# A change to a kernel

A Trainium2 kernel in Tile. Each change is traced through the code before it is run; then its result is given, and at the end why.

## The reference

~~~python
import math
import jax, jax.numpy as jnp
from jax import lax
import numpy as np
D_MODEL = 4096
BATCH = 1
SEQ = 256
DEPTH = 1
N_MIXERS = 2
N_HEADS = 32
HEAD_DIM = D_MODEL // N_HEADS
ATT_WIDTH = N_HEADS * HEAD_DIM
CONV_WIDTH = D_MODEL
CONV_GROUPS = 32
CONV_K = 3
Q_BLOCK = 128
RMS_EPS = 1e-6
kernel_name = "hybrid_stickbreak_shortconv_trunk"
def rms_norm(x, g):
    xf = x.astype(jnp.float32)
    y = xf * lax.rsqrt(jnp.mean(xf * xf, axis=-1, keepdims=True) + RMS_EPS)
    return (y * g.astype(jnp.float32)).astype(x.dtype)
def stick_breaking_attention(q, k, v):
    b, h, s, dh = q.shape
    nb = s // Q_BLOCK
    scale = 1.0 / math.sqrt(dh)
    q_blocks = q.reshape(b, h, nb, Q_BLOCK, dh).transpose(2, 0, 1, 3, 4)
    s_pos = jnp.arange(s)
    def one_block(args):
        blk, qb = args
        t_pos = blk * Q_BLOCK + jnp.arange(Q_BLOCK)
        causal = s_pos[None, :] < t_pos[:, None]
        z = jnp.einsum('bhqd,bhkd->bhqk', qb, k,
                       preferred_element_type=jnp.float32) * scale
        log_fail = jnp.where(causal, jax.nn.log_sigmoid(-z), 0.0)
        suffix = lax.cumsum(log_fail, axis=3, reverse=True) - log_fail
        log_a = jax.nn.log_sigmoid(z) + suffix
        a = jnp.where(causal, jnp.exp(jnp.where(causal, log_a, 0.0)), 0.0)
        return jnp.einsum('bhqk,bhkd->bhqd', a.astype(v.dtype), v)
    out = lax.map(one_block, (jnp.arange(nb), q_blocks))
    return out.transpose(1, 2, 0, 3, 4).reshape(b, h, s, dh)
def attn_branch(xn, w_in, w_out):
    b, s, _ = xn.shape
    proj = xn @ w_in
    q, k, v, g = jnp.split(proj, 4, axis=-1)
    to_heads = lambda t: t.reshape(b, s, N_HEADS, HEAD_DIM).transpose(0, 2, 1, 3)
    o = stick_breaking_attention(to_heads(q), to_heads(k), to_heads(v))
    o = o.transpose(0, 2, 1, 3).reshape(b, s, ATT_WIDTH)
    return (o * jax.nn.silu(g)) @ w_out
def causal_depthwise_conv(u, w):
    c = u.shape[-1]
    return lax.conv_general_dilated(
        u, w.astype(u.dtype)[:, None, :], window_strides=(1,),
        padding=((CONV_K - 1, 0),), dimension_numbers=('NWC', 'WIO', 'NWC'),
        feature_group_count=c)
def conv_branch(xn, w_in, conv_w, w_out):
    proj = xn @ w_in
    gb, gc, u, g = jnp.split(proj, 4, axis=-1)
    y = gb * causal_depthwise_conv(gc * u, conv_w)
    return (y * jax.nn.silu(g)) @ w_out
def setup_inputs(seed: int = 0) -> dict:
    key = jax.random.key(seed)
    ks = jax.random.split(key, 10)
    f32 = jnp.float32
    nrm = lambda k, shape, fan_in: jax.random.normal(k, shape, f32) * (fan_in ** -0.5)
    gain = lambda k: 1.0 + 0.02 * jax.random.normal(k, (D_MODEL,), f32)
    return {
        "x": jax.random.normal(ks[0], (BATCH, SEQ, D_MODEL), f32),
        "norm_attn": gain(ks[1]),
        "w_in_attn": nrm(ks[2], (D_MODEL, 4 * ATT_WIDTH), D_MODEL),
        "w_out_attn": nrm(ks[3], (ATT_WIDTH, D_MODEL), ATT_WIDTH),
        "norm_conv": gain(ks[4]),
        "w_in_conv": nrm(ks[5], (D_MODEL, 4 * CONV_WIDTH), D_MODEL),
        "conv_w": nrm(ks[6], (CONV_K, CONV_WIDTH), CONV_K),
        "w_out_conv": nrm(ks[7], (CONV_WIDTH, D_MODEL), CONV_WIDTH),
        "final_norm": gain(ks[8]),
    }
def reference(x, norm_attn, w_in_attn, w_out_attn, norm_conv, w_in_conv, conv_w,
              w_out_conv, final_norm):
    h = x
    for i in range(DEPTH):
        if i % N_MIXERS == 0:
            h = h + attn_branch(rms_norm(h, norm_attn), w_in_attn, w_out_attn)
        else:
            h = h + conv_branch(rms_norm(h, norm_conv), w_in_conv, conv_w, w_out_conv)
    return rms_norm(h, final_norm)
_drawn_inputs = setup_inputs
def setup_inputs(seed=0):
    import zlib
    import numpy as np
    out = dict(_drawn_inputs(seed))
    spreads = {}
    factors = {'norm_attn': 4.925, 'final_norm': 2.829}
    for name, (base, spread) in spreads.items():
        noise = np.random.default_rng([zlib.crc32(name.encode()), seed]).standard_normal(out[name].shape)
        drawn = base * np.exp(spread * noise) if base else spread * noise
        out[name] = __import__('jax').numpy.asarray(drawn.astype(out[name].dtype))
    for name, factor in factors.items():
        out[name] = (out[name] * factor).astype(out[name].dtype)
    return out
~~~

## The kernel

This version passes the check below. Parts that the changes do not touch are left out, as marked.

~~~python
import heapq
import math
from contextlib import ExitStack
import concourse.bass as bass
import concourse.tile as tile
from concourse import mybir
from concourse._compat import with_exitstack
from concourse.masks import make_identity
F32 = mybir.dt.float32
F32R = mybir.dt.float32r
BF16 = mybir.dt.bfloat16
AF = mybir.ActivationFunctionType
ALU = mybir.AluOpType
AX = mybir.AxisListType
PSUM = bass.MemoryType.PSUM
DRAM = bass.MemoryType.DRAM
P = 128
S = 256
D = 4096
H = 32
NT = S // P
KC = D // P
CW = 256
HG = CW // P
NB = D // CW
W = 2 * CW
NJ = D // W
KT = 4
NS = KC // KT
HALF = KT // 2
FINE = KC // HALF
EPS = 1e-6
WARM = 10
SEVEN_IN, MIX_IN = (1,3,5,6),(0,2,4,7)
SEVEN_AFTER, MIX_AFTER = (1, 3, 6), (0, 2, 5)
RAW_BUFS = 9
PAIRS, LOWS = 6, 5
KEPT = 6
# ... lines 39 to 46 stand in the diff
GATE_AT = 4
HEAD_SOON, GATE_SOON = 10.0, 12.0
SPREAD = (8, 1.2)
HEADS_AHEAD = 2
HEADS_LATER = 15
AHEAD, SUMS_AHEAD = 0.0, 6.0
PIPE = 1
T3_LEAD = 500
FOURTH_IN, FOURTH_OUT = (5, 6), (1,)
FOURTH_AHEAD = 10.0
RAW_LEAD = 1000
EARLY = 2.5
TEN_WAIT = 1000
LAST_WAIT = 1000
QK_LEAD = 1500
CAST_AHEAD = 6.0
# ... lines 63 to 69 stand in the diff
AWAY, PLACE_H = (0, 1, 2), (0, 1, 0, 1, 0, 2)
EVICT = 0
PLAIN = {"C11": 1, "C21": 4, "C12": 7, "C22": 6}
PLAIN_FORMS = ("A11", "A21", "A12", "A22")
EIGHT_FORMS = PLAIN_FORMS + ("D1", "D2")
SEVEN_FORMS = ("A11", "S3", "A12", "A22", "S1", "S4", "S2")
PLACES = {f: k for forms in (SEVEN_FORMS, EIGHT_FORMS) for k, f in enumerate(forms)}
def fine(steps):
    return tuple(HALF * s + j for s in steps for j in range(HALF))
SEVEN = fine(SEVEN_IN) + tuple(HALF * s for s in MIX_IN)
SEVEN_OUT = fine(SEVEN_AFTER) + tuple(HALF * s for s in MIX_AFTER)
def part(t, k, *prods):
    return (t, k), HALF, tuple((b, f, j, j) for j in range(HALF) for b, f in prods)
# ... lines 83 to 97 left out
MIXED_PARTS = (
# ... lines 99 to 101 left out
    ((1, 0), 2, ((5, "A21", 1, 1), (3, "D1", 1, 1), (7, "S3", 0, 0))),
    ((0, 0), 2, ((6, "S2", 0, 0), (4, "A22", 0, 1))),
    ((1, 1), 1, ((5, "S1", 0, 0),)),
)
MIXED_ROLES, CLOSING_ROLES = "abcdef", CLOSING
CLOSING_PARTS = tuple(MIXED_PARTS[MIXED_ROLES.index(r)] for r in CLOSING_ROLES)
def plain_parts(banks):
    return tuple(
        part(t, k, (banks[f"C1{t + 1}"], f"A1{k + 1}"), (banks[f"C2{t + 1}"], f"A2{k + 1}"))
        for t in range(2)
# ... lines 112 to 120 stand in the diff
    return 98 + n / 1.2
def tensor_ns(n):
    return 226.4 * n / 512
class Plan:
    TAIL = {"tensor": 190, "vector": 114, "scalar": 125, "gpsimd": 50, "sync": 50}
    LEAD = 0
    class Engine:
        def __init__(self, tc, engine):
            self.tc, self.engine = tc, engine
        def __getattr__(self, name):
# ... lines 131 to 146 left out
    def run(self, until=math.inf):
        while self.events and self.events[0][0] <= until:
            self.now, _, f, args = heapq.heappop(self.events)
# ... lines 150 to 152 left out
        assert not self.asleep, list(self.asleep)
        assert not any(r[2] for r in self.rings.values()), [n for n, r in self.rings.items() if r[2]]
    def start(self, work):
        self.later(self.now, self.step, work)
# ... lines 157 to 160 left out
    def tell(self, name):
        assert name not in self.told, name
        self.told[name] = self.now
        for f in self.asleep.pop(name, ()):
            f()
    def until(self, *names, lead=0):
        def request(go):
            missing = [n for n in names if n not in self.told]
            if missing:
                self.asleep.setdefault(missing[0], []).append(lambda: request(go))
            else:
                self.later(max([self.now] + [self.told[n] + lead for n in names]), go)
        return request
    def ring(self, name, places):
        self.rings[name] = [places, 0, []]
    def take(self, *names, first=False):
        def request(go, k=0):
            if k == len(names):
                self.later(self.now, go)
                return
            ring = self.rings[names[k]]
            if ring[1] < ring[0]:
                ring[1] += 1
                request(go, k + 1)
            else:
                ring[2].insert(0 if first else len(ring[2]), lambda: request(go, k + 1))
        return request
    def give(self, *names):
        for name in names:
            ring = self.rings[name]
            assert ring[1], name
            if ring[2]:
                ring[2].pop(0)()
            else:
                ring[1] -= 1
    def work(self, engine, cost, emit, key=None, after=None, hold=True, moves=(), wait=0, tail=None):
# ... lines 197 to 201 left out
        def ready(go):
            self.serial += 1
            item = (self.here if key is None else key, self.serial, cost, emit, after, go, hold, moves, tail)
# ... lines 205 to 208 left out
    def pour(self):
        heads = [q[0] for q in self.queues if q]
        if heads:
            rounds = (self.now - self.poured) / sum(h[1] for h in heads)
# ... lines 213 to 219 left out
    def next_landing(self):
        self.pours += 1
        heads = [q[0] for q in self.queues if q]
        if heads:
            rounds = max(min(h[0] for h in heads), 0.0)
            self.later(self.now + rounds * sum(h[1] for h in heads), self.landing, self.pours)
    def landing(self, pour):
# ... lines 227 to 229 left out
        for which, q in enumerate(self.queues):
# ... lines 231 to 233 left out
    def turn(self, engine):
        if self.free[engine] > self.now or not self.waiting[engine]:
            return
        _, _, cost, emit, after, go, hold, moves, tail = heapq.heappop(self.waiting[engine])
# ... lines 238 to 241 left out
        if moves:
            left = [len(moves)]
            def landed():
                left[0] -= 1
                if not left[0]:
                    if after:
                        after()
                    if hold:
                        go()
            which = engine == "gpsimd"
            for k, (packets, ns) in enumerate(moves):
                self.later(self.now + cost * k / len(moves) + self.BEFORE[which], self.arrive, which, [packets, ns, landed])
        elif after:
            self.later(seen, after)
        if not (moves and hold):
            self.later(seen if hold else end, go)
# ... lines 258 to 269 left out
):
    nc = Plan(tc)
    scale = 1.0 / math.sqrt(P)
    cp = ctx.enter_context(tc.tile_pool(name="const", bufs=1))
    wp = ctx.enter_context(tc.tile_pool(name="weights", bufs=1))
# ... lines 275 to 277 left out
    att = ctx.enter_context(tc.tile_pool(name="att", bufs=1, space=PSUM))
    rooms = ExitStack()
    ap = rooms.enter_context(tc.tile_pool(name="attention", bufs=1))
    ep = None
    tc.nc.scalar.preload_act_table_set("natural_log_exp_and_others")
    def minus(out_, full, part):
        nc.vector.tensor_tensor(out=out_, in0=full, in1=part.bitcast(F32), op=ALU.subtract)
    units = []
    for u in range(NB):
        cols = ((u, NB + u), (2 * NB + u, 3 * NB + u))
        units.append(("plain" if u < 1 else "mixed", w_in, cols))
    OUT0 = len(units)
    wide = lambda c: (2 * c, 2 * c + 1)
    for c in range(0, NJ, 2):
        units.append(("first" if c == 0 else "mixed", w_out, (wide(c), wide(c + 1))))
    LAST = len(units) - 1
    def steps_of(u):
        return LAST_STEPS if u == LAST else OUT0_STEPS if u == OUT0 else range(NS)
# ... lines 296 to 298 left out
        return SEVEN_AFTER, () if u == OUT0 else MIX_AFTER
    parts, quads = [], []
    for u, (kind, w, cols) in enumerate(units):
        sevens, mixes = sevens_of(u)
        last_seven = max((at_ for at_, s in enumerate(steps_of(u)) if s in sevens or s in mixes), default=-1)
        for at_, s in enumerate(steps_of(u)):
            quads.append(tuple((w, c, s) for c in cols))
            if kind == "plain":
                which = PLAIN_PARTS
# ... lines 308 to 314 stand in the diff
                    dict(u=u, s=s, i=i, tile=(len(quads) - 1, *tile_), prods=prods, quad=len(quads) - 1,
                         size=size, seven=which in (SEVEN_PARTS, MIXED_PARTS, CLOSING_PARTS),
                         mixed=which in (MIXED_PARTS, CLOSING_PARTS),
                         role=(CLOSING_ROLES if which is CLOSING_PARTS else "abcdefg")[i] if i < 7 else "",
                         late=at_ < last_seven)
                )
    if PIPE:
        late, turn = [], []
        for k, p in enumerate(parts):
            if p["seven"] and p["i"] > LATE_FROM and p["late"]:
                late.append(p)
                continue
            turn.append(p)
            if late and p["quad"] != late[0]["quad"] and (p["i"] == LATE_BEHIND if p["seven"] else p["i"] == 0):
                now = [q for q in late if q["quad"] < p["quad"]]
                turn += now
                late = [q for q in late if q not in now]
        assert not late and len(turn) == len(parts)
        parts = turn
# ... lines 334 to 352 stand in the diff
        place_of.setdefault((p["u"], s), g * PRODUCT)
        left["step", p["u"], s] = left.get(("step", p["u"], s), 0) + 1
        left["part", n] = left.get(("part", n), 0) + 1
    place_of[LAST + 1, 0] = len(order) * PRODUCT
    def place_at(u, s):
        u, s = u + int(s // FINE), s % FINE
        a = place_of[u, int(s)]
        b = place_of.get((u, int(s) + 1), place_of.get((u + 1, 0), a))
        return a + (b - a) * (s - int(s))
# ... lines 362 to 364 left out
    def dve(emit, n, key=None, **kw):
        n = n if isinstance(n, tuple) else (n,)
        cost = sum(vector_ns(m) for m in n) + 122 * (len(n) - 1)
        return nc.work("vector", cost, emit, soon() if key is None else key, **kw)
    def act(emit, n, key=None, **kw):
        n = n if isinstance(n, tuple) else (n,)
        cost = sum(scalar_ns(m) for m in n) + 100 * (len(n) - 1)
        return nc.work("scalar", cost, emit, soon() if key is None else key, **kw)
    def ten(emit, cost, last=False):
        return nc.work("tensor", cost, emit, nc.here - 1e4, wait=LAST_WAIT if last else TEN_WAIT)
    def moved(engine, emit, sizes, key, after=None, hold=False, adds=False, run=2048):
# ... lines 376 to 380 left out
        return nc.work(engine, issue * len(sizes), emit, key, after=after, hold=hold, moves=moves)
# ... lines 382 to 384 left out
    for name, places in (
        ("raw", RAW_BUFS), ("w", PAIRS), ("low", LOWS), ("gh", 3), ("one", 1), ("two", 1),
        ("qkh", 1), ("f", 1), ("att", 1), ("heads", 1),
# ... lines 388 to 390 left out
    raw, wh, wl = {}, {}, {}
    lows_left, tile_left = {}, {}
    quad_parts = {}
    for n, p in enumerate(parts):
        quad_parts.setdefault(p["quad"], []).append(n)
        tile_left[p["tile"]] = tile_left.get(p["tile"], 0) + 1
    def load():
        seven = [parts[quad_parts[q][0]]["seven"] for q in range(len(quads))]
        tiles = []
        for q in range(len(quads)):
            turn = ((1, 0), (0, 0), (0, 1), (1, 1)) if seven[q] else ((0, 0), (0, 1), (1, 0), (1, 1))
            for k, tile_ in enumerate(turn):
                tiles.append((4 * q + k - (EARLY if seven[q] and not k else 0), q, *tile_))
        begin = []
        for _, q, t, k in sorted(tiles):
            if 1 < q < NS:
                yield nc.until(("used", 0, max(HALF * q - LOAD_AHEAD, 0)))
            yield nc.take("raw")
            raw[q, t, k] = wp.tile([P, HG, HALF, CW], F32, tag="raw", name=f"raw{q}_{t}{k}", bufs=RAW_BUFS)
            if seven[q] and (t, k) == (1, 0):
                nc.start(add_block(q))
            if q == 0:
                begin.append((t, k))
                whole = slice(0, 1) if len(begin) == 1 else slice(0, HALF)
                nc.start(iter([fill(0, t, k, whole, *(("raw", 0, t, k, j) for j in range(whole.stop)))]))
                if len(begin) == 4:
                    t, k = begin[0]
                    nc.start(iter([fill(0, t, k, slice(1, HALF), *(("raw", 0, t, k, j) for j in range(1, HALF)))]))
            else:
                yield fill(q, t, k, slice(0, HALF), ("raw", q, t, k))
        nc.tell("loaded")
    def fill(q, t, k, at_, *names):
        w, blocks, s = quads[q][t]
        r = raw[q, t, k]
        key = first[quad_parts[q][0]] + t if q else place_of[0, at_.start] + 2 * t + k
        def both():
            for i, c in enumerate(blocks):
                nc.sync.dma_start(r[:, i, at_, :], w[c, s][:, HALF * k + at_.start : HALF * k + at_.stop, :])
        return moved(
            "sync", both, [CW * (at_.stop - at_.start)] * HG, key,
            after=lambda: [nc.tell(name) for name in names],
        )
    def add_block(q):
# ... lines 434 to 436 left out
        n = 1 if parts[quad_parts[q][0]]["mixed"] else HALF
        def both():
            b, c = blocks
            nc.gpsimd.dma_start(
                r[:, :, 0:n, :], w[b : c + 1 : c - b, s, :, HALF : HALF + n, :].rearrange("i p k n -> p i k n"),
                accum_op=ALU.add,
            )
        yield moved(
            "gpsimd", both, [n * CW * HG], first[quad_parts[q][0]] - 2e4, after=lambda: nc.tell(("T3", q)), adds=True,
# ... lines 446 to 451 left out
    def low_done(n):
        lows_left[n] -= 1
        if not lows_left[n]:
            nc.tell(("lows", n))
            tile_done(*parts[n]["tile"])
    def sums(q):
        a, b, c, d, e, f, *g = sorted(quad_parts[q], key=lambda n: parts[n]["role"])
        mixed = parts[a]["mixed"]
        fourth = not mixed and parts[a]["s"] in (FOURTH_IN if parts[a]["u"] < OUT0 else FOURTH_OUT)
        near, far = (0, 0), (1, 0)
        for tile_ in (near, far, (0, 1), (1, 1)):
            tile_left[(q, *tile_)] += 1
        def add(to, other, n, op=ALU.add, place=0):
            x, y, z = raw[(q, *to)], raw[(q, *near)], raw[(q, *other)]
            if mixed:
                x, y, z = x[:, :, place, :], y[:, :, 0, :], z[:, :, 0, :]
            return dve(
                lambda: nc.vector.tensor_tensor(out=x, in0=y, in1=z, op=op), W if mixed else HALF * W,
                first[n] - (FOURTH_AHEAD if fourth and op == ALU.subtract else SUMS_AHEAD) * 1e3,
            )
        yield nc.until(("T3", q), lead=T3_LEAD)
        yield nc.until(("lows", a))
        yield add(near, far, e, ALU.subtract)
        tile_done(q, *far)
        def second():
# ... lines 477 to 480 left out
        def moved_third():
            yield nc.until(("lows", b))
            x, y = raw[(q, 0, 1)], raw[(q, *near)]
            yield moved(
                "gpsimd", lambda: nc.gpsimd.dma_start(x, y, accum_op=ALU.add), [HALF * W], first[g[0]] - 2e4,
                after=lambda: nc.tell(("T4", q)), adds=True, run=4096,
# ... lines 487 to 509 left out
    def cast(n, c, there):
        yield nc.until(*there, lead=RAW_LEAD if there[0][0] == "raw" else 0)
        h, full = halves(wh, n, c)
        yield act(lambda: nc.scalar.copy(h, full), (c.stop - c.start) * W, key_of(n, c) - CAST_AHEAD * 1e3)
        nc.tell(("cast", n, c.start))
    def halves(tiles, n, c):
        full = raw[parts[n]["tile"]][:, :, c, :].rearrange("p i c n -> p c i n")
# ... lines 517 to 521 left out
    def low(n, c):
        yield nc.until(("cast", n, c.start), *((FIRST[min(n + 3 * c.start, 2)],) if parts[n]["quad"] == 0 else ()))
        h, full = halves(wh, n, c)
        l, _ = halves(wl, n, c)
# ... lines 526 to 532 left out
    def split():
        for n, p in enumerate(parts):
# ... lines 535 to 538 left out
            wh[n] = wp.tile([P, HALF, W], F32R, tag="wh", name=f"wh{n}", bufs=PAIRS)
# ... lines 540 to 552 left out
    def low_ring(n):
        return "low" if n < n_parts - max(KEPT - LOWS, 0) else "raw"
    def split_low():
        for n in range(n_parts):
            yield nc.take(low_ring(n))
            yield nc.until(("cast", n, 0))
            bufs = LOWS if low_ring(n) == "low" else RAW_BUFS
            wl[n] = wp.tile([P, HALF, W], F32R, tag={"low": "wl"}.get(low_ring(n), "raw"), name=f"wl{n}", bufs=bufs)
# ... lines 561 to 570 left out
    def both_parts(i, to, f, key):
        h, l = (t[:, to, :] for t in forms[i])
        n = (to.stop - to.start) * P
        yield act(lambda: nc.scalar.copy(h, f), n, key - 1e3)
        yield dve(lambda: minus(l, f, h), n, key)
    def sums_of(i, y, what, key):
        tt = nc.vector.tensor_tensor
        if i not in (SEVEN_OUT if what == "p" else SEVEN):
            y4 = y.rearrange("p (a b) c -> p a b c", a=HALF)
# ... lines 580 to 582 left out
            yield from both_parts(i, slice(4, 6), y4[:, :, 0, :], key)
        else:
            def four():
# ... lines 586 to 588 left out
                tt(out=y[:, 2, :], in0=y[:, 2, :], in1=y[:, 3, :], op=ALU.add)
            yield dve(four, (P, P, P, P), key)
            yield from both_parts(i, slice(4, 7), y[:, 1:4, :], key)
# ... lines 592 to 594 left out
            yield from both_parts(i, slice(1, 2), y[:, 0:1, :], key)
        nc.tell(("form", what, i))
    def blocks_of(i):
        key = place_of[0, i] - FORM_LEAD
        tag = ("one", "two", "qkh", "gh")[i % 4]
        yield nc.take(tag)
        pool, bufs = (wp, 3) if tag == "gh" else (ap, 1)
        y = pool.tile([P, HALF, S], F32, tag=tag, name=f"xs{i}", bufs=bufs)
# ... lines 603 to 606 left out
        s, j = divmod(i, HALF)
        gain = lambda c: gcol[:, s * KT + HALF * c + j : s * KT + HALF * c + j + 1]
        if i:
            yield moved("sync", lambda: nc.sync.dma_start(y, xT[s][:, j:KT:HALF, :]), [HALF * S], key - 1 if i > 1 else 2.5,
                        hold=True)
            def scaled():
                for c in range(HALF):
                    nc.scalar.activation(y[:, c, :], y[:, c, :], AF.Copy, scale=gain(c))
                nc.scalar.copy(h[:, 0:4, :], y4)
            yield act(scaled, (S, S, 2 * S), key - 2e3)
            yield dve(lambda: minus(l[:, 0:4, :], y4, h[:, 0:4, :]), 2 * S, key)
        else:
            for k in range(HALF):
                yield moved("scalar", lambda: nc.scalar.dma_start(y[:, k, :], xT[s][:, HALF * k + j, :]), [S], key - 1,
                            hold=k == 1, after=k == 0 and (lambda: nc.tell("x0")) or None)
                if k == 0:
                    yield moved("scalar", lambda: nc.scalar.dma_start(gcol, gain_in), [KC], key - 1,
                                after=lambda: nc.tell("gain"))
            for c in range(HALF):
                hc, lc = (t[:, 2 * c : 2 * c + 2, :].rearrange("p a b -> p (a b)") for t in (h, l))
                at_ = key + 2 * c * PRODUCT
                yield dve(
                    lambda: nc.vector.tensor_scalar(
                        out=hc, in0=y[:, c, :], scalar1=gain(c), scalar2=None, op0=ALU.mult
                    ),
                    S, at_ - 10,
# ... lines 633 to 635 left out
                yield dve(
                    lambda: nc.vector.scalar_tensor_tensor(
                        out=lc, in0=y[:, c, :], scalar=gain(c), in1=hc.bitcast(F32), op0=ALU.mult, op1=ALU.subtract
                    ),
                    S, at_ + 1,
# ... lines 641 to 644 left out
        if not i:
            yield nc.until(*(("low", n, 1) for n in range(4)))
            def scaled():
                for c in range(HALF):
                    nc.scalar.activation(y[:, c, :], y[:, c, :], AF.Copy, scale=gain(c))
            yield act(scaled, (S, S), later)
        yield from sums_of(i, y4, "n", later)
# ... lines 652 to 657 left out
    nc.start(nc.take("gh") for _ in range(1))
# ... lines 659 to 662 left out
    nc.vector.memset(idle, 0.0)
    warm = att.tile([P, W], F32, tag="att", name="warm")
    for _ in range(WARM):
        nc.tensor.matmul(warm, idle[:, 0:P], idle, start=True, stop=True)
    ident = ap.tile([P, P], F32, name="ident")
    make_identity(tc.nc, ident)
    tri_f = wp.tile([P, P], F32, tag="gh", name="tri_f", bufs=3)
    nc.gpsimd.memset(tri_f, -1.0)
    nc.gpsimd.affine_select(
        out=tri_f, in_=tri_f, compare_op=ALU.is_ge, fill=0.0, base=0, pattern=[[-1, P]], channel_multiplier=1,
# ... lines 673 to 680 stand in the diff
    NQ = NJ
    ssq_x = cp.tile([P, NT, NQ], F32, name="ssq_x")
    rs = {}
    def x_stats():
        for i in range(NT * NQ):
            t, q = divmod(i, NQ)
            w = D // NQ
            yield nc.until(("used", 0, STATS[0] + i * STATS[1] // 16))
            if i >= 8:
                yield nc.until(("stat", i - 8))
            nc.start(x_stat(i, t, q, w))
    def x_stat(i, t, q, w):
        xr = sp.tile([P, w], F32, tag=f"x{'hl'[i % 2]}{FINE - 4 + i % 8 // 2}", name=f"xr{i}")
        yield moved(
            "sync", lambda: nc.sync.dma_start(xr, x[t * P : (t + 1) * P, q * w : (q + 1) * w]), [w], soon(), hold=True
        )
        yield act(lambda: nc.scalar.activation(xr, xr, AF.Square, accum_out=ssq_x[:, t, q : q + 1]), w)
        nc.tell(("stat", i))
    def x_factor():
        yield nc.until(*(("stat", i) for i in range(NT * NQ)))
        tot = cp.tile([P, NT], F32, name="ssq_xt")
        def total():
            nc.vector.reduce_sum(tot, ssq_x, axis=AX.X)
            nc.vector.tensor_scalar(out=tot, in0=tot, scalar1=1.0 / D, scalar2=EPS, op0=ALU.mult, op1=ALU.add)
        yield dve(total, (128, 128))
        r = cp.tile([P, NT], F32, name="rin_r")
        def root():
            nc.scalar.activation(r, tot, AF.Ln)
            nc.scalar.activation(r, r, AF.Exp, scale=-0.5)
        yield act(root, (128, 128))
        rs["v"] = cp.tile([P, NT], F32, name="rin_v")
        def factor():
            for t in range(NT):
                c = slice(t, t + 1)
                e = newton(r[:, c], tot[:, c], f"rin{t}")
                nc.vector.tensor_tensor(out=rs["v"][:, c], in0=r[:, c], in1=e, op=ALU.mult)
        yield dve(factor, (128,) * 6)
        nc.tell("factor")
# ... lines 719 to 722 left out
    def combine(u, one, two, what):
        bank = ev[u]
        key = place_of[u + 1, fine(steps_of(u + 1))[0]] - EVICT
        def add(to, f, n, b):
            return dve(lambda: nc.vector.tensor_tensor(out=to, in0=b, in1=f, op=ALU.add), W, key + n)
        def copy(to, f):
            return act(lambda: nc.scalar.copy(to, f), W, key - 2e3)
        def scaled(f, t, what):
            if u < OUT0:
                yield act(
                    lambda: nc.scalar.activation(f, f, AF.Copy, scale=rs["v"][:, t : t + 1]), W, key + 1e3
                )
            nc.tell(("rows", u, what, t))
        yield copy(two[:, 0, :], bank[1])
        yield copy(one[:, 0, :], bank[1])
        nc.give("b1")
        def early():
            yield nc.until(("full", u, 6))
            yield add(two[:, 0, :], two[:, 0, :], 0, bank[6])
            nc.give("b6")
            yield nc.until(("full", u, 7))
            yield add(two[:, 1, :], two[:, 0, :], 0, bank[7])
            nc.give("b7")
            nc.tell(("early", u))
        def first_():
            yield nc.until(("full", u, 2))
            yield add(one[:, 0, :], one[:, 0, :], 1, bank[2])
            nc.give("b2")
            nc.start(scaled(one[:, 0, :], 0, 0))
            yield nc.until(("full", u, 4), ("early", u))
            yield add(one[:, 1, :], two[:, 1, :], 2, bank[4])
            nc.give("b4")
            nc.tell(("fourth", u))
            yield from scaled(one[:, 1, :], 1, 0)
            yield nc.until(("rows", u, 0, 0))
            nc.tell((what[0], u))
        def second():
            yield nc.until(("full", u, 5), ("fourth", u))
            if u < OUT0:
                both = bank[5].rearrange("p (a b) -> p a b", a=1).broadcast_to([P, NT, W])
                yield dve(lambda: nc.vector.tensor_tensor(out=two, in0=both, in1=two, op=ALU.add), NT * W, key + 3)
            else:
                for t in (1, 0):
                    yield add(two[:, t, :], two[:, t, :], 3, bank[5])
            nc.give("b5")
            nc.start(scaled(two[:, 1, :], 1, 1))
            yield nc.until(("full", u, 3))
            yield add(two[:, 0, :], two[:, 0, :], 4, bank[3])
            nc.give("b3")
            yield from scaled(two[:, 0, :], 0, 1)
            yield nc.until(("rows", u, 1, 1))
            nc.tell((what[1], u))
        together(early(), first_(), second())
    def out_of(u):
        if u < 1:
            yield nc.until(("full", u, PLAIN["C11"]), "factor")
        else:
            yield nc.until(("full", u, 1))
        yield nc.take("one", "two")
        one = st["qk", u] = ap.tile([P, NT, W], F32, tag="one", name=f"qk_sb{u}")
        two = st["gv", u] = ap.tile([P, NT, W], F32, tag="two", name=f"gv_sb{u}")
        if u >= 1:
            yield from combine(u, one, two, ("qk", "gv"))
            return
        key = place_of[u + 1, 0] - 2e3
        for dst, col, t in ((one, 1, 0), (one, 1, 1), (two, 2, 0), (two, 2, 1)):
            b = PLAIN[f"C{t + 1}{col}"]
            yield nc.until(("full", u, b))
            yield act(
                lambda: nc.scalar.activation(dst[:, t, :], ev[u][b], AF.Copy, scale=rs["v"][:, t : t + 1]), W, key
# ... lines 793 to 796 left out
    st, ev = {}, {}
# ... lines 798 to 815 left out
        tr = att.tile([P, 2, S], F32, tag="att", name=f"tr{u}_{i}")
# ... lines 817 to 823 left out
        yield ten(turn, 460, last=u == NB - 1)
# ... lines 825 to 830 left out
        z = att.tile([P, BW], F32, tag="att", name=f"z{u}_{i}")
# ... lines 832 to 838 left out
        yield ten(scores, 660, last=u == NB - 1)
# ... lines 840 to 862 left out
        yield ten(scan, 580, last=u == NB - 1)
# ... lines 864 to 880 left out
        yield ten(out_of_head, 665, last=u == NB - 1)
# ... lines 882 to 895 left out
        yield ten(turn, 240, last=u == NB - 1)
# ... lines 897 to 903 left out
    def heads(u):
# ... lines 905 to 912 left out
        yield moved(
            "gpsimd", lambda: nc.gpsimd.dma_start(spill[u], st["o", u]), [4 * P], soon(),
            after=lambda: (nc.give("gh"), nc.tell(("spilled", u)), nc.tell(("heads", u))),
# ... lines 916 to 932 left out
    def place_out(s, more):
        at_ = max(OUT0_FINE.index(s) + more, 0)
# ... lines 935 to 966 left out
    ssq_h = None
    def make_room():
        nonlocal ep, ssq_h
        rooms.close()
        ep = ctx.enter_context(tc.tile_pool(name="last", bufs=1))
        ssq_h = ep.tile([P, NT, NJ + 1], F32, name="ssq_h")
# ... lines 973 to 983 left out
    def send_away(c, t):
        away[c, t] = dp.tile([P, W], F32, name=f"away{c}_{t}")
        yield moved(
            "gpsimd", lambda: nc.gpsimd.dma_start(away[c, t], hs[c, t]), [W], soon(),
            after=lambda: nc.tell(("away", c, t)),
        )
    def fetch():
        yield nc.until("loaded", ("h", NJ - 3, 1))
        for c in AWAY:
            yield nc.take("raw")
            both = wp.tile([P, HG, HALF, CW], F32, tag="raw", name=f"back{c}", bufs=RAW_BUFS)
            for t in range(NT):
                h = hs[c, t] = both[:, t].rearrange("p k n -> p (k n)")
                yield moved(
                    "sync", lambda: nc.sync.dma_start(h, away[c, t]), [W], soon(),
                    after=lambda c=c, t=t: nc.tell(("back", c, t)),
# ... lines 1000 to 1005 left out
    def load_out(c, t):
        pool, tag = spare[c - (NJ - 4), "hl"[t]]
        xres[c, t] = pool.tile([P, W], F32, tag=tag, name=f"xres{c}_{t}", bufs=1)
        return moved(
            "sync", lambda: nc.sync.dma_start(xres[c, t], x[t * P : (t + 1) * P, c * W : (c + 1) * W]), [W], soon(),
            after=lambda: nc.tell(("xres", c, t)),
        )
    def load_gain(c):
        grow[c] = wp.tile([P, W], F32, tag="gh", name=f"grow{c}", bufs=3)
        return moved(
            "sync", lambda: nc.sync.dma_start(grow[c], gain_out[:, c * W : (c + 1) * W].partition_broadcast(P)), [W],
            soon(), after=lambda: nc.tell(("grow", c)),
        )
    def block_out(c, t):
        h = hs[c, t]
        yield moved(
            "gpsimd",
            lambda: nc.gpsimd.dma_start(h, x[t * P : (t + 1) * P, c * W : (c + 1) * W], accum_op=ALU.add), [W], soon(),
            hold=True, adds=True,
        )
        yield nc.take("att")
        junk = att.tile([P, W], F32, tag="att", name=f"sq{c}_{t}")
        yield act(lambda: nc.scalar.activation(junk, h, AF.Square, accum_out=ssq_h[:, t, c : c + 1]), W)
        nc.give("att")
        yield nc.until(("grow", c))
        yield dve(lambda: nc.vector.tensor_tensor(out=h, in0=h, in1=grow[c], op=ALU.mult), W)
# ... lines 1032 to 1034 left out
    def blocks_out(u, c):
        for d in range(2):
            for t in range(NT):
                yield nc.until(("used", u, fine(steps_of(u))[2 * (NT * d + t)]), ("C", u - 1))
                if t == 0:
                    yield nc.take("gh")
                    yield load_gain(c + d)
                yield from block_out(c + d, t)
            nc.give("gh")
    def first_h(u, c):
        yield nc.until(("full", u, SIDE))
        bank = ev[u]
        yield nc.take("raw", first=True)
        side = wp.tile([P, HG, HALF, CW], F32, tag="raw", name="side", bufs=RAW_BUFS)[:, 0].rearrange("p k n -> p (k n)")
        yield act(lambda: nc.scalar.copy(side, bank[SIDE]), W, nc.here)
        nc.give(RINGS[SIDE])
# ... lines 1051 to 1054 left out
        one, two = ([hs[c + k, t] for t in range(NT)] for k in range(2))
        yield act(lambda: nc.scalar.copy(two[1], side), W)
        nc.give("raw")
        key = place_of[u + 1, 0] - EVICT
        def add(to, f, n, b):
            return dve(lambda: nc.vector.tensor_tensor(out=to, in0=b, in1=f, op=ALU.add), W, key + n)
        def copy(to, f):
            return act(lambda: nc.scalar.copy(to, f), W, key - 2e3)
        def early():
            yield nc.until(("full", u, 6))
            yield add(two[0], two[0], 0, bank[6])
            nc.give("b6")
            yield nc.until(("full", u, 7))
            yield add(one[1], two[0], 0, bank[7])
            nc.give("b7")
            yield add(two[1], two[1], 2, one[1])
            nc.tell(("early", u))
        def second():
            yield nc.until(("full", u, 5), ("fourth", u))
            for t in (1, 0):
                yield add(two[t], two[t], 3, bank[5])
            nc.give("b5")
            yield nc.until(("full", u, 3))
            yield add(two[0], two[0], 4, bank[3])
            nc.give("b3")
            nc.tell(("C", u))
        yield nc.until(("full", u, 1))
        yield copy(two[0], bank[1])
        yield copy(one[0], bank[1])
        nc.give("b1")
        together(early(), second())
        yield nc.until(("full", u, 2))
        yield add(one[0], one[0], 1, bank[2])
        nc.give("b2")
        yield nc.until(("full", u, 4), ("early", u))
        yield add(one[1], one[1], 2, bank[4])
        nc.give("b4")
        nc.tell(("fourth", u))
    def mixed_h(u, c):
        yield nc.until(("full", u, 1))
# ... lines 1095 to 1098 left out
        yield from combine(u, Rows(c), Rows(c + 1), ("C1", "C2"))
        yield nc.until(("C1", u), ("C2", u))
        nc.tell(("C", u))
    def last_h():
        u, c = LAST, NJ - 2
        for pos in range(4):
            yield from used_forms(pos)
        yield nc.until(("h", c - 1, 1))
        for d in range(2):
            yield nc.take("gh")
# ... lines 1109 to 1112 left out
        bank = ev[u]
        one, two = ([hs[c + d, t] for t in range(NT)] for d in range(2))
        def add(to, f, g, n=W):
            return dve(lambda: nc.vector.tensor_tensor(out=to, in0=f, in1=g, op=ALU.add), n, URGENT)
        yield nc.until(("full", u, 1))
        yield act(lambda: nc.scalar.copy(two[0], bank[1]), W)
        yield act(lambda: nc.scalar.copy(one[0], bank[1]), W)
        nc.give("b1")
        yield nc.until(("full", u, 6))
        yield add(two[0], bank[6], two[0])
        nc.give("b6")
        yield nc.until(("full", u, 7))
        yield add(two[1], bank[7], two[0])
        nc.give("b7")
        yield act(lambda: nc.scalar.copy(one[1], two[1]), W)
        yield nc.until(*(("xres", c + d, t) for d in range(2) for t in range(NT)))
        for d, to in enumerate((one, two)):
            for t in (1, 0):
# ... lines 1131 to 1168 stand in the diff
        h = hs[c, t]
        if not t:
            yield nc.until(("factor", 0))
        yield dve(
# ... lines 1173 to 1205 stand in the diff
        nc.start(times_gain(t, NJ - 1, 25 + 1e3 * (1 - t)))
# ... lines 1207 to 1214 stand in the diff
            yield act(lambda: nc.scalar.activation(h, h, AF.Copy, scale=f), W, key)
        else:
            yield nc.work(
# ... lines 1218 to 1224 stand in the diff
        )
# ... lines 1226 to 1256 stand in the diff
            elif u < OUT0:
                what = "n"
            elif u == OUT0:
# ... lines 1260 to 1272 stand in the diff
    def in_turn(works):
        for w in works:
            yield from w
    together(*(out_of(u) for u in range(NB)))
    nc.start(in_turn(heads(u) for u in range(NB)))
    for s in range(FINE):
        nc.start(blocks_of_heads(s))
    U = OUT0
    nc.start(first_h(U, 0))
    for k, c in enumerate(range(0, NJ - 2, 2)):
# ... lines 1283 to 1288 left out
def kernel(**inputs):
# ... lines 1290 to 1292 left out
    from concourse import mybir as _mybir
    from concourse.bass_utils import run_bass_kernel_spmd as _run
    a = {k: _np.asarray(v) for k, v in inputs.items()}
    def tiles(w):
        n = w.shape[1] // CW
        return w.reshape(NS, KT, P, n, CW).transpose(3, 0, 2, 1, 4)
    x = a["x"].reshape(S, D)
    given = {
        "x": x,
        "xT": x.reshape(S, NS, KT, P).transpose(1, 3, 2, 0),
# ... lines 1303 to 1305 left out
        "gain_out": a["final_norm"].reshape(1, D),
# ... lines 1307 to 1315 left out
    args.append(nc.dram_tensor("out_0_dram", (S, D), F32, kind="ExternalOutput").ap())
# ... lines 1317 to 1319 left out
    return r.results[0]["out_0_dram"].reshape(1, S, D)
~~~

## The check

Each version is built for the chip and then run in the instruction-level simulator with its race detector on. The run must end, and the outputs must be finite and agree with the reference within bounds. A version can fail by a data race, a semaphore race, a deadlock, NaN or inf, wrong values, a read of memory that it has not written, or a refusal by the build. The simulator fills memory that was never written with NaN and refuses most reads of bytes that still belong to an earlier tile. Tile gives a tile its slot at its first write; tiles of one tag take their slots in the order in which the code first writes them, while other ready work may be reordered; a deadlock over slots is found when the kernel is built.

## Change 1, to the kernel above

~~~diff
--- before.py
+++ after.py
@@ -39,8 +39,9 @@
 OUT0_STEPS, FIRST_STEPS = (0, 1, 5, 2, 6, 4, 3, 7), 4
 LAST_SOON = 2.0
 IN_RAW = (1, 3, 5, 7, 9, 11)
+SPLIT_RING, SPLIT_FROM = 'b6', 4
 SIDE_RING = 'b7'
-LAST_STEPS = (2,6,5,1,0,7,3,4)
+LAST_STEPS = (0, 1, 2, 3, 5, 6, 7, 4)
 LATE_FROM, LATE_BEHIND = 5, 2
 CLOSING = "adebcf"
 HEAD_AT = (5, 9)
@@ -63,7 +64,6 @@
 BLOCKS_LATER = 1
 NEVER = -1e30
 OUT_ACT = (1, 4, 7)
-BEFORE_SUMS, AFTER_SUMS = (0, 2, 3), (5, 6)
 LOAD_AHEAD = 4
 FORM_LEAD = 0
 STATS = 2, 6
@@ -112,9 +112,9 @@
         for k in range(2)
     )
 PLAIN_PARTS = plain_parts(PLAIN)
-SIDE = 17
+SIDE, SPLIT = 17, 18
 BEFORE_PARTS = plain_parts({"C11": 2, "C21": 4, "C12": 3, "C22": SIDE})
-RINGS = {**{b: f"b{b}" for b in range(1, 8)}, SIDE: SIDE_RING}
+RINGS = {**{b: f"b{b}" for b in range(1, 8)}, SIDE: SIDE_RING, SPLIT: SPLIT_RING}
 def vector_ns(n):
     return 67 + 1.0417 * n
 def scalar_ns(n):
@@ -308,7 +308,7 @@
             elif kind == "first":
                 which = BEFORE_PARTS if at_ < FIRST_STEPS else SEVEN_PARTS if s in sevens else EIGHT_PARTS
             else:
-                mixed = CLOSING_PARTS if at_ == NS - 1 else MIXED_PARTS
+                mixed = CLOSING_PARTS if at_ >= NS - 1 - (u == LAST) else MIXED_PARTS
                 which = SEVEN_PARTS if s in sevens else mixed if s in mixes else EIGHT_PARTS
             for i, (tile_, size, prods) in enumerate(which):
                 parts.append(
@@ -334,19 +334,25 @@
     n_parts = len(parts)
     kept = range(n_parts - KEPT, n_parts)
     begun = len(PLAIN_PARTS) * NS
-    order = [(n, k) for n in range(begun) for k in range(len(parts[n]["prods"]))]
+    whole = slice(0, W)
+    both_cuts = slice(0, W // 2), slice(W // 2, W)
+    order = [(n, k, whole) for n in range(begun) for k in range(len(parts[n]["prods"]))]
     order.sort(key=lambda e: (parts[e[0]]["s"], parts[e[0]]["prods"][e[1]][2]))
-    order += [(n, k) for n in range(begun, n_parts - KEPT) for k in range(len(parts[n]["prods"]))]
+    order += [(n, k, whole) for n in range(begun, n_parts - KEPT) for k in range(len(parts[n]["prods"]))]
     for banks in ((4, 5), (2,), (3,)):
-        order += [(n, k) for n in kept for k, (b, *_) in enumerate(parts[n]["prods"]) if b in banks]
-    assert len(set(order)) == len(order) == sum(len(p["prods"]) for p in parts)
+        order += [(n, k, whole) for n in kept for k, (b, *_) in enumerate(parts[n]["prods"]) if b in banks]
+    split = order[-SPLIT_FROM:]
+    order[-SPLIT_FROM:] = [(n, k, cut) for cut in both_cuts for n, k, _ in split]
+    assert len({e[:2] for e in order}) == len(order) - SPLIT_FROM == sum(len(p["prods"]) for p in parts)
+    def bank_of(n, k, cut):
+        return SPLIT if cut == both_cuts[1] else parts[n]["prods"][k][0]
     starts, ends, first, left, place_of, piece_at = {}, {}, {}, {}, {}, {}
     PRODUCT = 3 * tensor_ns(W)
-    for g, (n, k) in enumerate(order):
+    for g, (n, k, cut) in enumerate(order):
         p = parts[n]
-        b = p["u"], p["prods"][k][0]
-        starts.setdefault(b, (n, k))
-        ends[b] = n, k
+        b = p["u"], bank_of(n, k, cut)
+        starts.setdefault(b, (n, k, cut))
+        ends[b] = n, k, cut
         s = HALF * p["s"] + p["prods"][k][2]
         first.setdefault(n, g * PRODUCT)
         piece_at.setdefault((n, p["prods"][k][3]), g * PRODUCT)
@@ -673,8 +679,8 @@
     )
     neg_tri = ap.tile([P, P], F32R, name="neg_tri")
     neg_one = neg_tri[:, 0:1].broadcast_to([P, P])
-    def newton(r, v, name, pool=cp):
-        e = pool.tile([P, 1], F32, name=f"{name}_e")
+    def newton(r, v, name):
+        e = cp.tile([P, 1], F32, name=f"{name}_e")
         nc.vector.scalar_tensor_tensor(out=e, in0=r, scalar=r, in1=v, op0=ALU.mult, op1=ALU.mult)
         nc.vector.tensor_scalar(out=e, in0=e, scalar1=-0.5, scalar2=1.5, op0=ALU.mult, op1=ALU.add)
         return e
@@ -1131,38 +1137,40 @@
                 yield add(to[t], to[t], xres[c + d, t])
         yield nc.until(*(("h", e, t) for e in range(NJ - 2) for t in range(NT)))
         yield nc.until(*(("back", e, t) for e in AWAY for t in range(NT)))
-        def squares(t):
+        def square(f, t, to, n=W):
             yield nc.take("att")
-            for k, cut in enumerate((slice(0, W // 2), slice(W // 2, W))):
-                b = bank[5 - 2 * (1 - t)]
-                junk = att.tile([P, W // 2], F32, tag="att", name=f"sq{t}_{k}")
-                yield add(two[t][:, cut], b[:, cut], two[t][:, cut], W // 2)
-                if k:
-                    nc.tell(("added", t))
-                yield act(
-                    lambda: nc.scalar.activation(
-                        junk, two[t][:, cut], AF.Square, accum_out=ssq_h[:, t, NJ - 1 + k : NJ + k]
-                    ),
-                    W // 2, URGENT,
-                )
+            junk = att.tile([P, n], F32, tag="att", name=f"sq{t}_{to}")
+            yield act(
+                lambda: nc.scalar.activation(junk, f, AF.Square, accum_out=ssq_h[:, t, to : to + 1]), (n, 0), URGENT
+            )
             nc.give("att")
+        def near_last():
+            yield nc.until(("full", u, 3))
+            yield add(two[0], bank[3], two[0])
+            nc.tell("added")
+            yield from square(two[0][:, both_cuts[0]], 0, NJ - 1, W // 2)
+            yield dve(lambda: before_last(0, NJ), (64, 64, 64), URGENT)
+            nc.tell("nearly")
         for t in (1, 0):
             yield nc.until(("full", u, 2 + 2 * t))
             yield add(one[t], bank[2 + 2 * t], one[t])
-            yield nc.take("att")
-            junk = att.tile([P, W], F32, tag="att", name=f"sq{t}")
-            yield act(lambda: nc.scalar.activation(junk, one[t], AF.Square, accum_out=ssq_h[:, t, c : c + 1]), W, URGENT)
-            nc.give("att")
+            yield from square(one[t], t, c)
             nc.start(times_gain(t, c, 1035 * (1 - t)))
-            yield dve(lambda: before_last(t), (64, 64), URGENT)
             if t:
+                yield dve(lambda: before_last(1, NJ - 1), (64, 64, 64), URGENT)
                 yield nc.until(("full", u, 5))
-                yield from squares(1)
+                yield add(two[1], bank[5], two[1])
+                yield from square(two[1], 1, NJ - 1)
                 yield add(two[0], bank[5], two[0])
+                nc.start(finish(1, NJ - 1))
             else:
-                yield nc.until(("full", u, 3), *(("scaled", k, 1) for k in BEFORE_SUMS))
-                yield from squares(0)
-            nc.start(finish(t))
+                nc.start(near_last())
+                yield nc.until(("full", u, SPLIT), "added")
+                cut = both_cuts[1]
+                yield add(two[0][:, cut], bank[SPLIT][:, cut], two[0][:, cut], W // 2)
+                yield from square(two[0][:, cut], 0, NJ, W // 2)
+                yield nc.until("nearly")
+                nc.start(finish(0, NJ))
     URGENT = -1e6
     mean_h, factor_of = {}, {}
     def times_gain(t, c, key=0):
@@ -1173,33 +1181,29 @@
             lambda: nc.vector.tensor_tensor(out=h, in0=h, in1=grow[c], op=ALU.mult), W, len(order) * PRODUCT + key
         )
         nc.tell(("h", c, t))
-    def before_last(t):
-        mean_h[t] = ep.tile([P, 1], F32, name=f"mean_h{t}")
-        nc.vector.reduce_sum(mean_h[t], ssq_h[:, t, 0 : NJ - 1], axis=AX.X)
-        nc.vector.tensor_scalar(
-            out=mean_h[t], in0=mean_h[t], scalar1=1.0 / D, scalar2=EPS, op0=ALU.mult, op1=ALU.add
-        )
-    def finish(t):
-        m = ep.tile([P, 1], F32, name=f"most{t}")
-        v = ep.tile([P, 1], F32, name=f"mean{t}")
+    def before_last(t, n):
+        m, w = mean_h[t] = [ep.tile([P, 1], F32, name=f"{k}_h{t}") for k in ("mean", "less")]
+        nc.vector.reduce_sum(m, ssq_h[:, t, 0:n], axis=AX.X)
+        nc.vector.tensor_scalar(out=m, in0=m, scalar1=1.0 / D, scalar2=EPS, op0=ALU.mult, op1=ALU.add)
+        nc.vector.tensor_scalar(out=w, in0=m, scalar1=-0.5, scalar2=None, op0=ALU.mult)
+    def finish(t, n):
+        e = ep.tile([P, 1], F32, name=f"less{t}")
         r = ep.tile([P, 1], F32, name=f"rout{t}")
         f = factor_of[t] = ep.tile([P, 1], F32, name=f"factor{t}")
-        first, second = ssq_h[:, t, NJ - 1 : NJ], ssq_h[:, t, NJ : NJ + 1]
-        def means():
-            for sums, before, after in ((first, mean_h[t], m), (second, m, v)):
-                nc.vector.scalar_tensor_tensor(
-                    out=after, in0=sums, scalar=1.0 / D, in1=before, op0=ALU.mult, op1=ALU.add
-                )
+        last = ssq_h[:, t, n : n + 1]
+        m, w = mean_h[t]
+        def less():
+            nc.vector.scalar_tensor_tensor(out=e, in0=last, scalar=-0.5 / D, in1=w, op0=ALU.mult, op1=ALU.add)
         def root():
-            nc.scalar.activation(r, second, AF.Ln, scale=1.0 / D, bias=m)
+            nc.scalar.activation(r, last, AF.Ln, scale=1.0 / D, bias=m)
             nc.scalar.activation(r, r, AF.Exp, scale=-0.5)
         def factor():
-            e = newton(r, v, f"rout{t}", ep)
-            nc.vector.tensor_tensor(out=f, in0=r, in1=e, op=ALU.mult)
-        yield dve(means, (64, 64), URGENT)
-        nc.tell(("means", t))
+            nc.vector.scalar_tensor_tensor(out=e, in0=r, scalar=r, in1=e, op0=ALU.mult, op1=ALU.mult)
+            nc.vector.scalar_tensor_tensor(out=f, in0=e, scalar=1.5, in1=r, op0=ALU.add, op1=ALU.mult)
+        nc.start(iter([dve(less, 64, URGENT, after=lambda: nc.tell(("less", t)))]))
         yield act(root, (128, 128), URGENT)
-        yield dve(factor, (64, 64, 64), URGENT)
+        yield nc.until(("less", t))
+        yield dve(factor, (64, 64), URGENT)
         for c in range(NJ):
             nc.start(send_out(c, t))
         nc.tell(("factor", t))
@@ -1207,8 +1211,6 @@
     def send_out(c, t):
         h, f = hs[c, t], factor_of[t]
         yield nc.until(("h", c, t))
-        if t and c in AFTER_SUMS:
-            yield nc.until((("added", "means")[AFTER_SUMS.index(c)], 0))
         key = len(order) * PRODUCT + 10 * c + 1e3 * (1 - t)
         queue = "scalar" if c in OUT_ACT else "sync"
         if c in OUT_ACT:
@@ -1218,7 +1220,6 @@
                 "vector", 67 + 0.53 * W,
                 lambda: nc.vector.tensor_scalar(out=h, in0=h, scalar1=f, scalar2=None, op0=ALU.mult), key,
             )
-            nc.tell(("scaled", c, t))
         yield moved(
             queue,
             lambda: getattr(nc, queue).dma_start(out[t * P : (t + 1) * P, c * W : (c + 1) * W], h), [W], key,
@@ -1226,31 +1227,32 @@
     def count_down(*name):
         left[name] -= 1
         return not left[name]
-    def done(n, k):
+    def done(n, k, cut):
         p = parts[n]
-        b, _, j, _ = p["prods"][k]
-        u, s = p["u"], HALF * p["s"] + j
-        if ends[u, b] == (n, k):
+        u, s, b = p["u"], HALF * p["s"] + p["prods"][k][2], bank_of(n, k, cut)
+        if ends[u, b] == (n, k, cut):
             nc.tell(("full", u, b))
         if count_down("part", n):
             nc.give("w", low_ring(n))
         if count_down("step", u, s):
             nc.tell(("used", u, s))
-    def product(n, k):
+    def product(n, k, cut):
         p = parts[n]
-        b, f, j, c = p["prods"][k]
+        _, f, j, c = p["prods"][k]
+        b = p["u"], bank_of(n, k, cut)
         h, l = forms[HALF * p["s"] + j]
         mm3(
-            ev[p["u"]][b],
+            ev[b[0]][b[1]][:, cut],
             (h[:, PLACES[f], :], l[:, PLACES[f], :]),
-            (wh[n][:, c, :], wl[n][:, c, :]),
-            starts[p["u"], b] == (n, k),
-            ends[p["u"], b] == (n, k),
+            (wh[n][:, c, cut], wl[n][:, c, cut]),
+            starts[b] == (n, k, cut),
+            ends[b] == (n, k, cut),
         )
     def products():
-        for g, (n, k) in enumerate(order):
+        for g, (n, k, cut) in enumerate(order):
             p = parts[n]
-            b, f, j, c = p["prods"][k]
+            _, f, j, c = p["prods"][k]
+            b = bank_of(n, k, cut)
             u, s = p["u"], HALF * p["s"] + j
             if u < 1:
                 what = "s"
@@ -1260,13 +1262,14 @@
                 what = "o"
             else:
                 what = "p"
-            if starts[u, b] == (n, k):
+            if starts[u, b] == (n, k, cut):
                 yield nc.take(RINGS[b])
                 ev.setdefault(u, {})[b] = acc.tile([P, W], F32, tag=RINGS[b], name=f"acc{u}_{b}")
             form = ("form", what, s) if g >= 4 * HALF else ("form", what, s, p["tile"][-1])
             yield nc.until(("low", n, c), form, lead=nc.LEAD)
             yield nc.work(
-                "tensor", PRODUCT, lambda: product(n, k), g * PRODUCT, after=lambda n=n, k=k: done(n, k), hold=False
+                "tensor", 3 * tensor_ns(cut.stop - cut.start), lambda: product(n, k, cut), g * PRODUCT,
+                after=lambda n=n, k=k, cut=cut: done(n, k, cut), hold=False,
             )
             nc.here = g * PRODUCT
     together(split(), split_low(), products(), x_stats(), x_factor(), constants())
~~~

### Trace

1. The diff in order.
 - Constants: `SPLIT_RING` is 'b6', `SPLIT_FROM` is 4, and `LAST_STEPS` becomes (0,1,2,3,5,6,7,4). `BEFORE_SUMS` and `AFTER_SUMS` go.
 - `SPLIT = 18` joins `RINGS`, on tag b6.
 - `mixed` takes `CLOSING_PARTS` for two positions of the last unit.
 - `order` entries carry a column cut. The last four are emitted twice, by halves.
 - `newton` loses its pool argument.
 - `last_h`: new `square`, `near_last` and SPLIT add.
 - `before_last` and `finish`: new arithmetic in [P,1] tiles of `ep`.
 - `send_out` loses two orderings.
 - `done`, `product` and `products` use `bank_of` and cuts.

2. Which parts end the order? For output units after the first the printed return is `SEVEN_AFTER`, `MIX_AFTER`, that is (1,3,6) and (0,2,5). Steps 7 and 4 are then in neither and take `EIGHT_PARTS`, so the `CLOSING_PARTS` edit selects nothing in the last unit. The `EIGHT_PARTS` lines are left out. The form list (A11..A22, D1, D2) and the combine, in which bank 5 feeds both rows of column two, fit banks 2, 3, 4 and 5. Kept parts then hold only banks in ((4,5),(2,),(3,)), and the assertion would stop the build if any product were dropped.

3. Does that assertion survive the split? `{e[:2]}` removes the four duplicates, and `len(order) - 4` equals the number of products. Slices are not hashed, since only pairs enter the set. `split` is a list here and is rebound by `def split()` later. The list is consumed at once by the comprehension, and `together(split(), ...)` sees the function.

4. Bank contents. Take g = N-8..N-5 with cut 0:256: `bank_of` gives 3, and the output is `ev[u][3][:, 0:256]`. Take g = N-4..N-1 with cut 256:512: `bank_of` gives 18, and the output is `ev[u][18][:, 256:512]`. Earlier bank 3 products write all 512 columns. `starts[LAST,3]` is a whole entry, so first_mm covers bank 3 once. `ends[LAST,3]` is the fourth cut-0 entry. `starts[LAST,18]` is the first cut-1 entry, so its first matmul clears that bank's bits and overwrites. The last_mm flag of bank 3 names only 256 columns; the Trainium skill's PSUM page says last_mm behaves as 0x0. The sum for columns 256:512 is bank 3 plus bank 18, and `add(two[0], bank[3], two[0])` and the cut add collect both.

5. Is anything unwritten read from bank 18? Columns 0:256 are never written. The only reader is `bank[SPLIT][:, cut]` with cut 256:512. No NaN enters there.

6. Does taking b6 deadlock? `yield nc.take(RINGS[18])` needs `nc.give("b6")`, which `last_h` issues after `add(two[0], bank[6], two[0])`. That waits for `("full", u, 1)` and `("full", u, 6)`, banks which only seven and mixed steps fill, at positions 0 to 5. Before it come `used_forms(pos)` for pos 0 to 3, `("h", c - 1, 1)` and two gh takes. `blocks_out` waits on used steps up to fine index 6, which is position 3. All these come from products earlier than the last four. The `xres` and `back` waits follow the give, so the SPLIT product does not depend on them. The path is acyclic. The body of `used_forms` is left out.

7. Do PE and VectorE meet in a bank? `near_last` reads b3 while PE writes 18 in b6. These are different banks. The earlier b6 tile is released by its own add, which Tile orders before the new first write.

8. Counters. `left["part", n]` and `left["step", u, s]` are incremented over the new order, so a split product counts twice, and `done` runs twice. A weight slot is given only after its second half. Operands `wh[n][:, c, cut]` and output `[:, cut]` are both 256 wide. `lambda n=n, k=k, cut=cut` binds the callback. The emit lambda is executed before the generator resumes.

9. Does the new `LAST_STEPS` break late parts? `last_seven` is position 5 (step 6). The seventh parts of steps 1 and 3 are late and go behind i == 2 of steps 2 and 5. Step 6 has late False, so `assert not late` holds. Six kept parts meet `PAIRS` = 6, and `low_ring` still gives five lows and one raw. The spare-tag lines are left out.

10. Columns of `ssq_h` (width 9). For t = 1: columns 0..5 come from `block_out`, 6 from one[1]. `before_last(1, 7)` sums 0..6, and `finish(1, 7)` adds column 7, the full 512 of two[1]. For t = 0: column 6 is one[0], 7 the left half, 8 the right half. `before_last(0, 8)` sums 0..7, and `finish(0, 8)` adds 8. Nothing is counted twice.

11. Is the left half squared before it is final? two[0] gets bank 5 in the t = 1 trip, then bank 3 in `near_last`; columns 0:256 then lack nothing. The right half is squared only after `"added"` and the SPLIT add. Gain is applied to two[t] by `times_gain(t, NJ - 1, ...)` inside `finish`, after all squares. Both users of the one att slot take and give it in turn. Names sq0_6..sq1_7 do not meet `sq{c}_{t}` with c up to 5.

12. The arithmetic. w = -0.5 m and e = -0.5 last/D + w = -0.5 v. Then e = r·r·e, and f = (e + 1.5)·r, which is the Newton step. r = exp(-0.5 ln(last/D + m)), and m already holds EPS. `less` is started apart, yet `factor` waits for `("less", t)`. Each operand is SBUF [P,1] with an fp32 immediate or pointer scalar, legal on VectorE and ScalarE. Three `ep` names go and three come per t: less, mean_h, less_h against most, mean, rout_e with mean_h. Growth is negligible.

13. Removed waits: `("scaled", k, 1)`, `("added", 0)` and `("means", 0)` only steered order between t = 1 outputs and t = 0 sums. They touch different tiles. Data orderings `("h", c, t)` and `("factor", 0)` remain. Other `newton` calls shown pass three arguments.

14. Weighing. The riskiest new access is the write of bank 18 into b6 late in the last unit. It is closed by `nc.give("b6")` after the bank 6 add and by the start flag at `starts[LAST, 18]`. What remains is the unprinted `used_forms` and spare tags under the new step order. No printed line leads to a failure, so the forecast is a pass.

Verdict before the run: it passes the check (chance of passing: 82 in 100).

### Result

The version passed the check. It also gave the right result on a Trainium2 chip.

## Why change 1 passed

A near version gave wrong values:

~~~text
output 0 (1, 256, 4096): relative error 1.909e-01 (under 2e-2 is asked for); farthest at (0, 216, 2428): -9.174896240234375 for -12.67131519317627
~~~

From that version to this one (the hunks that bear on the fault; 8 others are left out):

~~~diff
--- before.py
+++ after.py
@@ -1149,6 +1155,6 @@
             yield nc.until(("full", u, 2 + 2 * t))
             yield add(one[t], bank[2 + 2 * t], one[t])
+            yield from square(one[t], t, c)
             nc.start(times_gain(t, c, 1035 * (1 - t)))
-            yield from square(one[t], t, c)
             if t:
                 yield dve(lambda: before_last(1, NJ - 1), (64, 64, 64), URGENT)
~~~

The easiest place to break is the squaring of `one[t]`. `square` reads the tile that `times_gain` multiplies in place by `grow[c]`. In this version `yield from square(one[t], t, c)` stands before `nc.start(times_gain(t, c, 1035 * (1 - t)))`, so the sum is of ungained values. The deciding rule comes from the code: the mean square must be taken before the final gain.

The near version has these two lines reversed. For t = 1 `times_gain` has no wait on a factor; for t = 0 `yield nc.until(("factor", 0))` holds it until the squares are in. So likely only rows 128 to 255 went wrong. The gain is about 2.829, its square about 8.0. One of eight blocks counted 8 times gives (7 + 8) / 8 = 1.875, and a factor of 0.730 of the right one. The message shows row 216 at -9.17 for -12.67, a ratio of 0.724. An error of 0.27 in half the rows is 0.27 / 1.414 = 0.191, and the message has 1.909e-01. Tile keeps the emitted order of these two, since both access the same tile `one[t]` and one writes it, so values go wrong with no race.

The bank 18 split is a separate change that this message does not point to.

The trace in hindsight. The forecast was right. Step 11 came nearest: it checked that the gain on `two[t]` follows all squares, but did not test `one[t]`, where the near version broke. The closing step named bank 18 as the riskiest access; the message points to the square and gain order instead.

Step 12 is false in "three come per t": `most`, `mean` and `rout_e` go, and only `less_h` and `less` come, so three go and two come. Its Newton arithmetic recounts correctly.

Steps 2, 6 and 9 leaned on left-out lines: `EIGHT_PARTS`, `used_forms` and the spare tags. The pass settles the doubts on `used_forms` and the spare tags for this build.

To carry over. When a tail is reordered around a norm, check for every tile squared into the sum, not only the last ones, that the in-place gain is started after its square, and look separately at each row block whose gain has no wait of its own.
